# A change to a kernel

A Trainium2 kernel in raw Bass. Each change is traced through the code before it is run; then its result is given, and at the end why.

## The inputs

From the reference program:

~~~python
D_MODEL = 2048
BATCH = 1
SEQ = 256
DEPTH = 2
EPS = 1e-6
M_WIDTH = D_MODEL // 4
M_HEAD_DIM = 128
M_HEADS = M_WIDTH // M_HEAD_DIM
M_CHUNK = 128
M_CONV = 4
S_WIDTH = D_MODEL // 4
S_GROUP = 16
S_GROUPS = S_WIDTH // S_GROUP
S_STATE = 64
S_DT_MIN = 0.001
S_DT_MAX = 0.1
N_WIDTH = D_MODEL - M_WIDTH - S_WIDTH
N_HEAD_DIM = 128
N_HEADS = N_WIDTH // N_HEAD_DIM
N_KV_HEADS = N_HEADS // 4
CMP_BLOCK = 32
CMP_STRIDE = 16
CMP_HIDDEN = N_HEAD_DIM
SLC_BLOCK = 64
SLC_TOPK = 16
WINDOW = 512
Q_BLOCK = 128
ROPE_THETA = 10000.0
NEG_INF = -1e30
FORCED_SCORE = 1e9
D_FF = ((8 * D_MODEL // 3 + 127) // 128) * 128
FFN_CONV = 3
PROJ_SIZES = (2 * M_WIDTH, M_WIDTH, M_WIDTH, M_HEADS, M_HEADS, S_WIDTH, N_WIDTH, 6 * N_KV_HEADS * N_HEAD_DIM, 3 * N_HEADS)
D_PROJ = 4 * M_WIDTH + 2 * M_HEADS + S_WIDTH + N_WIDTH + 6 * N_KV_HEADS * N_HEAD_DIM + 3 * N_HEADS
kernel_name = "hybrid_mlstm_s5_nsa_trunk"
~~~

The reference program's inputs, by name, type and shape:

~~~text
x: float32 [1, 256, 2048]
c: float32 [1, 2048]
positions: int32 [1, 256]
w_ada: float32 [2, 2048, 12288]
b_ada: float32 [2, 12288]
g_pre_mix: float32 [2, 2048]
g_post_mix: float32 [2, 2048]
g_pre_ffn: float32 [2, 2048]
g_post_ffn: float32 [2, 2048]
w_in: float32 [2, 2048, 5152]
w_out: float32 [2, 2048, 2048]
m_conv_w: float32 [2, 4, 1024]
m_conv_b: float32 [2, 1024]
m_i_bias: float32 [2, 4]
m_f_bias: float32 [2, 4]
m_norm_g: float32 [2, 4, 128]
s_lam_re: float32 [2, 32, 64]
s_lam_im: float32 [2, 32, 64]
s_log_dt: float32 [2, 32]
s_b_re: float32 [2, 32, 64, 16]
s_b_im: float32 [2, 32, 64, 16]
s_c_re: float32 [2, 32, 16, 64]
s_c_im: float32 [2, 32, 16, 64]
s_d: float32 [2, 512]
s_w_glu: float32 [2, 512, 512]
s_b_glu: float32 [2, 512]
n_cmp_pos: float32 [2, 2, 32, 128]
n_cmp_w1: float32 [2, 2, 4096, 128]
n_cmp_w2: float32 [2, 2, 128, 128]
f_w_up: float32 [2, 2048, 11008]
f_conv_w: float32 [2, 3, 5504]
f_conv_b: float32 [2, 5504]
f_w_down: float32 [2, 5504, 2048]
~~~

## The kernel

This version passes the check below. Parts that the changes do not touch are left out, as marked.

~~~python
import numpy as np
import concourse.bass as bass
from concourse import mybir
from concourse.alu_op_type import AluOpType as ALU
from contextlib import ExitStack
F32 = mybir.dt.float32
F32R = mybir.dt.float32r
I32 = mybir.dt.int32
BF16 = mybir.dt.bfloat16
ACT = mybir.ActivationFunctionType
AX = mybir.AxisListType
P = 128
D, SEQ, DEPTH = 2048, 256, 2
EPS = 1e-6
KT = D // P
# ... lines 16 to 22 left out
SC = 2 * S_GROUP
SL = 4
# ... lines 25 to 30 left out
CW = 32
CG = P // CW
DFF = ((8 * D // 3 + 127) // 128) * 128
FT = DFF // P
# ... lines 35 to 43 left out
CH = KT * P // 2
# ... lines 45 to 64 left out
C_UP = C_OUT + 2 * KT
C_DOWN = C_UP + 4 * FT
# ... lines 67 to 80 left out
T_O, T_U, T_Q, T_KV, T_QK, T_V = 0, 4, 8, 16, 28, 36
NPROJ = 40
T_KC, T_VC, T_KS, T_VS, T_KW, T_VW = (T_KV + 2 * j for j in range(6))
W_S5 = NPROJ
# ... lines 85 to 92 left out
CMP_TILE, IN_TILE, OUT_TILE, GLU_TILE, MB_TILE = 10, 18, 22, 32, 35
# ... lines 94 to 124 left out
AW = 1024
AU = 6 * D // AW
# ... lines 127 to 142 left out
for _name, _w in (("g_pre_mix", KT), ("g_post_mix", KT), ("g_pre_ffn", KT), ("g_post_ffn", KT), ("m_conv_w", 32),
# ... lines 144 to 152 left out
for _name, _w in (("ident", P), ("ones", P), ("inv_freq", 1), ("half_pi", 1), ("quarter", 1), ("eps", 1), ("magic", 1),
                  ("rot", P), ("mask", 2 * P), ("mask_t", P), ("cmp_mask", TT * NC), ("cmp_valid", TT * NC),
# ... lines 155 to 159 left out
def trunk(nc, x, c_cols, pos, consts, aux_d, ada_d, ada_b, glu_d, stream, out):
    with ExitStack() as ctx:
        def sb(name, shape, dt=F32):
            return ctx.enter_context(nc.sbuf_tensor(name, shape, dt))
        xs = sb("xs", [P, TT, D])
        at_xs = nc.sbuf_base - TT * D * 4
        side = nc.alloc_sbuf_tensor_at("side", [P, TT * D], F32, offset=at_xs, align_bytes=32)
        scratch = sb("scratch", [P, 2 * KT * SEQ])
        at = nc.sbuf_base - 2 * KT * SEQ * 4
        hT = nc.alloc_sbuf_tensor_at("hT", [P, KT, 2, SEQ], F32R, offset=at, align_bytes=32)
        hT_hi, hT_lo = hT[:, :, 0, :], hT[:, :, 1, :]
        mix = sb("mix", [P, NMIX, SEQ])
        mix_lo = nc.alloc_sbuf_tensor_at("mix_lo", [P, KT, SEQ], F32R, offset=nc.sbuf_base - NMIX * SEQ * 4, align_bytes=32)
        ring = sb("ring", [P, RING, CH])
        w_hi = sb("w_hi", [P, SPLIT, CH], F32R)
        at_hi = nc.sbuf_base - SPLIT * CH * 4
        ada_hi = nc.alloc_sbuf_tensor_at("ada_hi", [P, SPLIT * CH], F32, offset=at_hi, align_bytes=32)
        w_lo = sb("w_lo", [P, SPLIT, CH], F32R)
        at_lo = nc.sbuf_base - SPLIT * CH * 4
        ada_lo = nc.alloc_sbuf_tensor_at("ada_lo", [P, SPLIT * CH], F32, offset=at_lo, align_bytes=32)
        x_hi = sb("x_hi", [P, 2, SEQ], F32R)
        cmp_s = nc.alloc_sbuf_tensor_at("cmp_s", [P, 2 * SEQ], F32, offset=nc.sbuf_base - 2 * SEQ * 4, align_bytes=32)
        ff_a = nc.alloc_sbuf_tensor_at("ff_a", [P, 2, SEQ], F32, offset=nc.sbuf_base - 2 * SEQ * 4, align_bytes=32)
# ... lines 183 to 188 stand in the diff
        aux = sb("aux", [P, A_W])
        cst = sb("cst", [P, K_W])
        rope_c = sb("rope_c", [P, SEQ])
        rope_s = sb("rope_s", [P, SEQ])
        mod = sb("mod", [P, 3, KT])
        mod2 = sb("mod2", [P, 3, KT])
        modA = sb("modA", [P, KT])
        gg = sb("gg", [P, KT])
        ada_b_c = sb("ada_b_c", [P, DEPTH * AU * UG])
        fold = sb("fold", [P, CW])
        unit_b = sb("unit_b", [P, P], BF16)
        causal_b = sb("causal_b", [P, P], BF16)
# ... lines 201 to 212 left out
        gt_d = nc.dram_tensor("gate_rows", (DEPTH, 2, D), F32).ap()
# ... lines 214 to 217 left out
        ps = ctx.enter_context(nc.psum_tensor("ps", [P, 8, 512], F32))
# ... lines 219 to 221 left out
        def K(name, a=None, b=None, p=P):
            o, w = K_OFF[name]
            return cst[0:p, o + (a or 0):o + (w if b is None else b)]
        ident, ones = K("ident"), K("ones")
        class Signal:
            def __init__(self, name, per_layer=None):
                self.sem = ctx.enter_context(nc.semaphore(name))
                self.per_layer = per_layer
                self.given = 0
            def by(self, ins, n=1):
                self.given += n
                ins.then_inc(self.sem, n)
                return ins
            def wait(self, eng, l, k):
                eng.wait_ge(self.sem, l * self.per_layer + k)
            def chain(self, eng, l, ins):
                self.by(ins)
                eng.wait_ge(self.sem, self.given)
        def sem(name):
            return ctx.enter_context(nc.semaphore(name))
        cst_in, cst_rest, x_in, c_in, pos_in = sem("cst_in"), sem("cst_rest"), sem("x_in"), sem("c_in"), sem("pos_in")
        aux_in = sem("aux_in")
        ring_full = [sem(f"ring_full{s}") for s in range(RING)]
        ada_full = [sem(f"ada_full{s}") for s in range(ASLOT)]
        out_done = [sem(f"out_done{t}") for t in range(TT)]
        w_used = sem("w_used")
        x_kept, x_back = sem("x_kept"), sem("x_back")
        x_root = sem("x_root")
        gain_in = sem("gain_in")
        hi_ready = sem("hi_ready")
        raw_free = sem("raw_free")
        head_used = sem("head_used")
        head_w_full = [sem(f"head_w_full{s}") for s in range(HS)]
        cmp_full = sem("cmp_full")
        xt_ready, sh_ready = sem("xt_ready"), sem("sh_ready")
        xhi_ready, xlo_ready = sem("xhi_ready"), sem("xlo_ready")
        head_full = [sem(f"head_full{s}") for s in range(HEAD_SLOTS)]
        b_in, bias_tr, bias_ready = sem("b_in"), sem("bias_tr"), sem("bias_ready")
        ada_step, ada_sum = sem("ada_step"), sem("ada_sum")
        mod_ready = sem("mod_ready")
# ... lines 262 to 268 stand in the diff
        dve = Signal("dve")
        act = Signal("act")
        x_ready = Signal("x_ready", 4)
        xn_ready = sem("xn_ready")
        h_tr = Signal("h_tr", 16)
        modA_ready = Signal("modA_ready", 2)
        h_hi = Signal("h_hi", 2 * KT)
        h_tmp = Signal("h_tmp", 2 * (8 - len(H_BY_ACT)))
        h_lo = Signal("h_lo", 16)
        y_done, y_sq = Signal("y_done", 2 * sum(Y_PARTS) - 2), Signal("y_sq", 2 * sum(Y_PARTS))
        half_sq = Signal("half_sq", 2)
# ... lines 280 to 285 stand in the diff
        gate_ev = Signal("gate_ev", 2)
        s5_pd, s5_pa = Signal("s5_pd", 3), Signal("s5_pa", 4)
        s5_turn, s5_tab = Signal("s5_turn", 2), Signal("s5_tab", 2)
        s5_u = Signal("s5_u", 1)
        s5_pow = Signal("s5_pow", UT)
        s5_bt, s5_bt_ev, s5_dd = Signal("s5_bt", 1), Signal("s5_bt_ev", 1), Signal("s5_dd", 1)
        s5_pb = Signal("s5_pb", UT)
        s5_tr, s5_tr_ev = Signal("s5_tr", UT), Signal("s5_tr_ev", UT)
        s5_own, s5_own_ev = Signal("s5_own", UT), Signal("s5_own_ev", UT)
        s5_zero = Signal("s5_zero", 1)
        st_in, st_out, st_own = sem("st_in"), sem("st_out"), sem("st_own")
# ... lines 297 to 319 left out
        ff_tap, ff_conv, ff_gelu, ff_mul = sem("ff_tap"), sem("ff_conv"), sem("ff_gelu"), sem("ff_mul")
        ff_side, ff_sum = sem("ff_side"), sem("ff_sum")
        every = [v for v in list(locals().values()) if isinstance(v, Signal)]
        S5T = mix[:, W_S5:W_S5 + 16, :]
        s5_u2, s5_cos, s5_sin, s5_dec = (
            S5T[:, 4 * i:4 * i + 4, :].rearrange("p a b -> p (a b)").rearrange("p (j n) -> p j n", j=ST) for i in range(4))
        gt_row = mix[:, W_S5 + 4:W_S5 + 12, :].rearrange("p a b -> p (a b)")
# ... lines 327 to 341 left out
        xT = mix[:, W_S5:W_S5 + KT, :]
# ... lines 343 to 345 left out
        def x_out(j):
            k = j % KT - X_TWICE
            if k >= 0:
                return hT[:, KT - X_KEPT // 2 + k // 2, k % 2, :], mix_lo[:, K_OUT[j % KT], :]
            return x_hi[:, j % 2, :], x_lo[:, j % 2, :]
        def y_count(n, t, q):
            return n * TT * Y_PARTS[0] + t * Y_PARTS[n] + q + 1
        def y_wait(eng, l, n, t, q):
            if t == TT - 1 and q == Y_PARTS[n] - 1:
# ... lines 355 to 360 stand in the diff
            return (TT * XN_PARTS + (TT * XN_PARTS - XN_FAR) * joint_count(l, n)) if l or n else 0
        def held(t):
            return mix[:, t:t + 4, :].rearrange("p a b -> p (a b)")
        def head_w(c):
            s = c % HS
            return ring[:, s, :] if s < RING else held((3 * KT // 2, KT // 2, 3 * KT // 4)[s - RING])
        def raw(l, n):
            if l == 0 and n < CMP_HELD:
                return held((W_S5 + 4, W_S5 + 8, W_S5 + 12, KT // 2, 3 * KT // 4)[n])
# ... lines 370 to 374 left out
        def mod_col(u):
            u = u % AU
            m, at = (mod2, (u - 4) * UG) if 4 <= u < 10 else (mod, (u + 2) % AU * UG)
# ... lines 378 to 384 left out
        blk_all = side[:, 0:2 * CB * CW].rearrange("p (v s w) -> p v s w", v=2, s=CB)
# ... lines 386 to 398 left out
        m_dt = [pair(W_S5), hflat[:, 512:1024]]
        m_swb = [pair(W_S5 + 2), hflat[:, 1536:2048]]
# ... lines 401 to 419 left out
        def _(sp):
# ... lines 421 to 423 left out
            def load(l, at, src):
# ... lines 425 to 438 left out
                to = ring[:, s, :]
                if at in RING_RAW[l][R_GLU:]:
                    to = to.rearrange("p (k n) -> p k n", k=4)
                sp.dma_start(to, src).then_inc(ring_full[s], 16)
# ... lines 443 to 508 left out
        def _(pool):
            def wait(sem_, value):
                value = value if isinstance(value, int) else pool.to_reg(value)
                pool.wait_ge(c_in, 16)
                pool.wait_ge(sem_, value)
            def unit(u):
                if not isinstance(u, int):
                    u = nc.s_assert_within(u, 0, DEPTH * AU - 1)
# ... lines 517 to 569 left out
        def _(pe):
# ... lines 571 to 577 left out
            def norm_transposes(l, n):
                for t in range(TT):
                    for b in range(8):
# ... lines 581 to 586 left out
                        for k in range(2):
                            m = pe.transpose(ps[:, b, k * SEQ + t * P:k * SEQ + (t + 1) * P],
                                             xn[:, t, (2 * b + k) * P:(2 * b + k + 1) * P], ident)
                        if t == TT - 1:
                            h_tr.by(m)
            def busy_until_scaled(l, n):
                x_half.wait(pe, l, 2 * n + 1)
                for i in range(9):
                    pe.matmul(ps[:, 0, 0:SEQ], ident, cst[:, 0:SEQ], start=True, stop=True)
# ... lines 596 to 668 left out
            for b in range(4):
                m = pe.matmul(ps[:, b, :], K("ones", p=1), c_row[:, b * 512:(b + 1) * 512], start=True, stop=True)
            m.then_inc(c_spread, 1)
            pe.wait_ge(b_in, 32)
            pe.transpose(ps[:, 4, 0:P], b_row[:, 0:P], ident)
            pe.transpose(ps[:, 4, P:P + 64], b_row[0:64, P:2 * P], K("ident", 0, 64, 64)).then_inc(bias_tr, 1)
# ... lines 675 to 677 left out
            def head_products(k):
                h_hi.wait(pe, 0, k + 1)
                for j in range(HT):
                    c = HG * (k // 2) + j // HW
                    if k % 2 == 0 and j % HW == 0:
                        pe.wait_ge(head_w_full[c % HS], c // HS * 16 + 16)
                    bank, off = head_tile(0, j)
                    o = j % HW * 2 * P + k % 2 * P
                    m = pe.matmul(ps[:, bank, off:off + SEQ], head_w(c)[:, o:o + P], h_f[:, k % HF, :],
                                  start=k == 0 and j % 2 == 0, stop=k == KT - 1 and j % 2 == 1)
                    if k == KT - 1:
                        m.then_inc(w_used, 2)
                    elif k % 2 and j % HW == HW - 1:
# ... lines 691 to 696 stand in the diff
                def s5_b_transposes():
                    pe.wait_ge(cst_rest, 16)
                    pe.wait_ge(aux_in, l * 16 + 16)
                    for part, name in ((0, "s_b_re"), (1, "s_b_im")):
                        for ut in range(UT):
                            m = pe.transpose(ps[:, s5_bank + part, ut * P:(ut + 1) * P], A(name, ut * P, (ut + 1) * P), ident)
                    s5_bt.by(m)
                def s5_in_weights(ut):
                    s5_pb.wait(pe, l, ut + 1)
# ... lines 706 to 712 left out
                    for part in range(2):
                        for q in range(SQ):
                            m = pe.transpose(ps[:, s5_bank + part, q * P:(q + 1) * P],
                                             pw_b[:, part, q, :, :].rearrange("p k c -> p (k c)"), ident)
                    s5_tr.by(m)
                def s5_own_weights(ut):
# ... lines 719 to 726 left out
                    for q in range(SQ):
# ... lines 728 to 733 left out
                        m = pe.matmul(ps[0:SC, own_bank, q * P:q * P + SC], ident[:, qs], s5_skip(ut)[:, qs],
# ... lines 735 to 765 left out
                def compress(i):
# ... lines 767 to 772 left out
                    for j in range(8):
                        pos_i = 8 * qr + j
                        g = pos_i % CG * CW
                        m = pe.matmul(ps[g:g + CW, 5, 0:P], blk_all[:, v, pos_i, :], raw(l, R_CMP + i)[:, j * P:(j + 1) * P],
# ... lines 777 to 790 left out
                def v_tokens(a):
# ... lines 792 to 794 left out
                    for h in range(2):
                        for s in range(2):
                            m = pe.transpose(ps[:, 4, (2 * h + s) * P:(2 * h + s + 1) * P],
                                             mix[:, (T_VS, T_VW)[a] + h, s * P:(s + 1) * P], ident)
                    vt_mm.by(m)
                def m_tokens(ck):
# ... lines 801 to 805 left out
                    for h in range(MH):
                        m = pe.transpose(ps[:, 7, h * P:(h + 1) * P], mix[:, T_V + h, ck * P:(ck + 1) * P], ident)
# ... lines 808 to 821 left out
                def select(bank, r, ck):
# ... lines 823 to 825 left out
                    for h in range(MH):
                        m_last[0] = pe.matmul(ps[:, bank, h * P:(h + 1) * P], K("sel", h * P, (h + 1) * P, 4),
# ... lines 828 to 832 left out
                        m_last[0] = pe.matmul(ps[:, bank, h * P:(h + 1) * P], mix[:, T_QK + 4 + h, ck * P:(ck + 1) * P],
                                              mix[:, T_QK + h, ck * P:(ck + 1) * P], start=True, stop=True)
                def gate_columns():
                    in_ev.wait(pe, l, N_G + 1)
                    for t in range(TT):
                        m = pe.transpose(ps[:, 7, 32 * t:32 * t + 24], sg24[:, t * P:(t + 1) * P], K("ident", 0, 24, 24))
                    sg_mm.by(m)
                def scores(n):
                    g, qt, kind = ITEMS[n]
# ... lines 842 to 848 stand in the diff
                    for h in range(GQ):
                        q = mix[:, T_Q + GQ * g + h, qt * P:(qt + 1) * P]
                        if kind == 0:
                            m = pe.matmul(ps[:, 2, h * 16:h * 16 + NC], q, kcT[:, g * NC:(g + 1) * NC],
                                          start=True, stop=True)
                        else:
                            kt = (T_KS if kind == 1 else T_KW) + g
                            nk = (qt + 1) * P
                            pe.matmul(ps[:, 2 + h // 2, (h % 2) * SEQ:(h % 2) * SEQ + nk], q, mix[:, kt, 0:nk],
                                      start=h % 2 == 0, stop=False)
                            if h % 2:
                                m = pe.matmul(ps[:, 2 + h // 2, :].rearrange("p (c s) -> p c s", c=2)[:, :, qt * P:(qt + 1) * P],
                                              unit_b[:, :], causal_b[:, :].unsqueeze(1).to_broadcast([P, 2, P]),
                                              start=False, stop=True)
                    ns_s.by(m)
                def weights_t(n):
# ... lines 865 to 872 left out
                    for s in range(1 if kind == 0 else qt + 1):
                        for h in range(GQ):
                            if kind == 0:
                                m = pe.transpose(ps[0:NC, 4, h * P:(h + 1) * P], pr[:, n % 2, h, 0:NC], ident)
                            else:
                                m = pe.transpose(ps[:, 4 + s, h * P:(h + 1) * P], pr[:, n % 2, h, s * P:(s + 1) * P], ident)
# ... lines 879 to 902 left out
                for n in range(0 if l else HT, NT):
# ... lines 904 to 936 left out
                        if n == OUT_AT[i]:
                            s5_out(*divmod(i, 3))
                    if n == ITEM_TILE - 2:
                        v_tokens(0)
                    if n == ITEM_TILE:
                        v_tokens(1)
                    if 0 <= n - ITEM_TILE < NI:
                        scores(n - ITEM_TILE)
                    if 0 <= n - ITEM_TILE - 1 < NI:
# ... lines 946 to 951 stand in the diff
                        glu_z.wait(pe, l, 4)
                        mg_d.wait(pe, l, 2)
                        for ck in range(2):
                            pe.transpose(ps[:, 7, 4 * ck:4 * ck + 4], rows(3, ck * P, (ck + 1) * P), K("ident", 0, 4, 4))
                        m_row.wait(pe, l, 1)
                        for ck in range(2):
                            m = pe.transpose(ps[:, 7, 8 + 4 * ck:12 + 4 * ck], rows(0, ck * P, (ck + 1) * P), K("ident", 0, 4, 4))
                        mb_mm.by(m)
                    if n == NT - 2:
                        select(2, 6, 0)
                    if n == NT - 1:
                        mc_a.wait(pe, l, 2)
                        ns_e.wait(pe, l, NI)
# ... lines 965 to 1018 left out
                def m_back(ck, bank):
                    m_h.wait(pe, l, ck + 1)
                    for h in range(MH):
                        m = pe.transpose(ps[:, bank, h * P:(h + 1) * P], m_hb[:, h * P:(h + 1) * P], ident)
                    m_tr.by(m)
                vt_ev.wait(pe, l, 4)
                for h in range(MH):
                    m = pe.transpose(ps[:, 7, h * P:(h + 1) * P], mix[:, T_QK + 4 + h, 0:P], ident)
# ... lines 1027 to 1094 left out
                        m.then_inc(w_used, 1)
                def up(i, k):
                    for col in range(2):
                        c = S_UP + 4 * k + 2 * col
                        wide_proj(l * NS + i * BODY + c, c, (2 * k + col) % FREE,
                                  l * (FREE + 2 * FT) + i * 10 + (2 * k + col + 1))
                first_up()
                for k in range(1, 5):
                    up(0, k)
# ... lines 1104 to 1110 stand in the diff
                    to_tokens(l * NS + i * BODY + c, l * NXS + i * 10 + (X_OUT + k), c, k if peeled else k + 2,
                              (l + 1) * (FREE + 2 * FT) if peeled and k == 0 else None)
                for k in range(10):
                    down(0, k, peeled=True)
                with pe.Fori(1, 4) as i:
                    for k in range(10):
                        down(i, k)
                down(4, 0)
                last_to_tokens(l, (l + 1) * NS - 4, (l + 1) * NXS - 2, NS - 4, FT - 2)
        @block.scalar
        def _(s):
# ... lines 1122 to 1130 left out
            s.activation(ada_b_c[:, :], ps[:, 4, 0:DEPTH * AU * UG], ACT.Copy).then_inc(bias_ready, 1)
# ... lines 1132 to 1136 left out
            for l in range(DEPTH):
                def w_head(c, i=0, used=True, l=l):
# ... lines 1139 to 1142 left out
                    s.activation(w_hi[:, c % SPLIT, :], ring[:, at % RING, :], ACT.Copy).then_inc(hi_ready, 1)
                def x_head(k, t, used=None, flip=0):
# ... lines 1145 to 1147 left out
                    s.activation(x_hi[:, (k + flip) % 2, :], src, ACT.Copy).then_inc(xhi_ready, 1)
                def x_head_out(j):
# ... lines 1150 to 1155 left out
                    s.activation(x_out(j)[0], mtile(K_OUT[j % KT]), ACT.Copy).then_inc(xhi_ready, 1)
                def first_root(t):
                    x_sq.by(s.activation(junk, xs[:, t, :], ACT.Square, accum_out=stat[:, t:t + 1]))
                    x_sq.wait(s, 0, t + 1)
                    rstd.by(s.activation(stat[:, 2 + t:3 + t], stat[:, t:t + 1], ACT.Sqrt, bias=K("eps"), scale=1.0 / D))
                def square_y(n, t, q):
# ... lines 1162 to 1166 left out
                    if q == 0:
                        before = K("eps") if n else half_sum[:, 2 + t:3 + t]
# ... lines 1169 to 1172 left out
                    else:
                        act.chain(s, l, s.activation(col, col, ACT.Identity, bias=before, scale=1.0 / D))
# ... lines 1175 to 1184 left out
                def first_half(t):
# ... lines 1186 to 1190 left out
                    act.chain(s, l, s.activation(half_sum[:, 2 + t:3 + t], half_sum[:, t:t + 1], ACT.Identity,
                                                 bias=K("eps"), scale=1.0 / D))
                def joint(n, ln, c):
                    last = Y_PARTS[n] - 1
                    s.activation(half_sum[:, 7:8], K("eps"), ACT.Sqrt)
# ... lines 1196 to 1216 left out
                def h_evac(n, heads):
                    modA_ready.wait(s, l, n + 1)
                    for b in range(8):
                        if b in heads:
                            w_head(heads[b])
                        h_tr.wait(s, l, 8 * n + b + 1)
                        for k in (2 * b, 2 * b + 1):
                            src = ps[:, b, k % 2 * SEQ:(k % 2 + 1) * SEQ]
                            if b in H_BY_ACT:
                                s.activation(h_t[:, k, :], src, ACT.Identity, bias=modw(n + 1)[:, 1, k:k + 1],
                                             scale=modA[:, k:k + 1])
# ... lines 1228 to 1235 stand in the diff
                if l:
                    h_evac(0, {1: 1, 2: 2, 4: 3})
                def head_scaled(t):
                    s.wait_ge(x_root, t + 1)
                    for i in range(XN_PARTS):
                        part = slice(i * D // XN_PARTS, (i + 1) * D // XN_PARTS)
                        s.activation(xn[:, t, part], xs[:, t, part], ACT.Identity, scale=stat[:, 4 + t:5 + t]).then_inc(xn_ready, 1)
                def head_turned(b):
                    h_tr.wait(s, 0, b + 1)
                    s.activation(xT[:, 2 * b:2 * b + 2, :].rearrange("p a b -> p (a b)"), ps[:, b, :], ACT.Copy
# ... lines 1246 to 1257 left out
                def in_tile(n):
# ... lines 1259 to 1272 left out
                    else:
# ... lines 1274 to 1277 left out
                        if n2 is not None:
                            to = rp_buf(n2)[:, t - ROPE_TILES[n2], :]
# ... lines 1280 to 1283 left out
                            s.activation(to[0:64, :], ps[64:P, bank, off:off + SEQ], ACT.Copy, scale=-scale)
                            s.activation(to[64:P, :], ps[0:64, bank, off:off + SEQ], ACT.Copy, scale=scale)
                        in_ev.by(s.activation(mix[:, t, :], src, ACT.Copy, scale=scale))
                def blocks(kv):
# ... lines 1288 to 1292 left out
                    s.activation(blk_all[:, kv, :, 0:CW:CW - 1], e, ACT.Copy)
                    t = (T_KC, T_VC)[kv]
                    x4 = mix[:, t:t + NKV, :].rearrange("p h (n s) -> p s h n", s=CS)
                    for hf in range(2):
                        b = s.activation(blk[:, kv, hf * CS:(hf + 1) * CS, :, :], x4[:, :, :, hf:hf + NC], ACT.Copy)
                    blk_ready.by(b)
                def tables(n):
                    t = (s5_sin, s5_cos)[n]
                    s5_turn.wait(s, l, n + 1)
                    s5_tab.by(s.activation(t, t, ACT.Sin, scale=-TWO_PI_IN, bias=K("half_pi") if n else 0.0))
                def s5_tokens(k):
                    if k == 0:
                        in_ev.wait(s, l, 4)
                    for q in range(SQ):
                        u = mix[SC * q:SC * (q + 1), T_U:T_U + 4, :].rearrange("p a (n s) -> p a n s", s=SL)
                        m = s.activation(s5_u2[SC * k:SC * (k + 1), q::SQ, :], u[:, :, :, SL - 1 - k], ACT.Copy)
# ... lines 1309 to 1314 left out
                def s5_b_columns():
                    s5_bt.wait(s, l, 1)
                    s.activation(A("s_b_re"), ps[:, s5_bank, :], ACT.Copy)
                    s5_bt_ev.by(s.activation(A("s_b_im"), ps[:, s5_bank + 1, :], ACT.Copy))
# ... lines 1319 to 1324 left out
                def s5_skips():
                    for ut in range(UT):
                        m = s.activation(s5_skip(ut), ident, ACT.Identity, scale=A("s_d", ut, ut + 1))
                    s5_dd.by(m)
                def in_weights(ut):
# ... lines 1330 to 1332 left out
                    s.activation(pw_in[:, 0, :], ps[:, s5_bank, :], ACT.Copy)
                    s5_tr_ev.by(s.activation(pw_in[:, 1, :], ps[:, s5_bank + 1, :], ACT.Copy))
                    s5_tr_ev.wait(s, l, ut + 1)
                    to = slice(ut % 2 * 512, ut % 2 * 512 + 512)
                    s.dma_start(d_in[l, :, ut // 2, :, to].rearrange("r p x -> p r x"), pw_in).then_inc(st_in, 16)
                def out_weights(ut):
# ... lines 1339 to 1341 left out
                    to = slice(ut % 2 * 512, ut % 2 * 512 + 512)
                    for part in range(2):
                        s.dma_start(d_out[l, part, ut // 2, :, to].rearrange("p (j x) -> p j x", j=SQ),
                                    pw_c[:, part, :, 1:SL + 1, :].rearrange("p j k c -> p j (k c)")).then_inc(st_out, 16)
                def own_weights(ut):
# ... lines 1347 to 1352 left out
                    for k in range(SL):
                        n = (k + 1) * SC
                        m = s.activation(pw_own[SC * k:SC * (k + 1), :, P - n:P], src[:, :, 0:n], ACT.Copy)
# ... lines 1356 to 1359 left out
                def s5_gelu(h):
                    raw_used.wait(s, l, R_OUT + 3 * h + 3)
                    y = ps[:, 6 - h, :].rearrange("p (u q n) -> p u q n", u=2, q=SQ)
                    for q in range(SQ):
                        to = mix[SC * q:SC * (q + 1), T_U + 2 * h:T_U + 2 * h + 2, :].rearrange("p a (n s) -> p a n s", s=SL)
                        for k in range(SL):
                            m = s.activation(to[:, :, :, k], y[SC * k:SC * (k + 1), :, q, :], ACT.Gelu_apprx_tanh)
# ... lines 1367 to 1378 left out
                def weights_out(n):
# ... lines 1380 to 1383 left out
                    if kind == 0:
                        ns_pt.by(s.activation(pt[0:NC, 0, :], ps[0:NC, 4, :], ACT.Copy))
                    else:
                        ns_pt.by(s.activation(pt[:, 0:qt + 1, :], ps[:, 4:4 + qt + 1, :], ACT.Copy))
                def heads_out(n):
                    g, qt, kind = ITEMS[n]
                    ns_o.wait(s, l, n + 1)
                    ns_y.by(s.activation(mix[:, T_Q + GQ * g:T_Q + GQ * (g + 1), qt * P:(qt + 1) * P],
                                         ps[:, 6, :].rearrange("p (h t) -> p h t", h=GQ), ACT.Copy))
# ... lines 1393 to 1398 left out
                def compress_part(i):
# ... lines 1400 to 1402 left out
                    ch_p.by(s.activation(cmp_part, ps[:, 5, 0:P], ACT.Copy))
# ... lines 1404 to 1406 left out
                if l == 0:
# ... lines 1408 to 1410 left out
                    for sg in (x_near, x_bias):
                        sg.given += TT
                        s.sem_inc(sg.sem, TT)
# ... lines 1414 to 1441 left out
                for n in range(0 if l else HT, NT):
# ... lines 1443 to 1481 left out
                    if n == N_G + 2:
                        sg_mm.wait(s, l, 1)
                        sg_ev.by(s.activation(gates_t[:, :, :], ps[:, 7, 0:64].rearrange("p (t n) -> p t n", t=2)[:, :, 0:24],
                                              ACT.Copy))
                    if n == CMP_TILE + N_CMP + 2:
                        cc_mm.wait(s, l, 1)
                        cc_ev.by(s.activation(kcT, ps[:, 4, 0:30], ACT.Copy))
                        cc_ev.by(s.activation(vct[:, :, :].rearrange("p h e -> p (h e)"), ps[0:NC, 4, 256:512], ACT.Copy))
# ... lines 1490 to 1492 left out
                    if n in (ITEM_TILE - 2, ITEM_TILE):
# ... lines 1494 to 1496 left out
                        vt_ev.by(s.activation(vtok[:, a, :, :, :].rearrange("p h s e -> p (h s e)"), ps[:, 4, :], ACT.Copy))
# ... lines 1498 to 1500 left out
                        exps(n - ITEM_TILE)
                    if n - ITEM_TILE - 2 in (2, 5, 8, 11):
                        heads_out(n - ITEM_TILE - 2)
                    if n == ITEM_TILE + 1:
                        gate_ev.wait(s, l, 2)
                        act.chain(s, l, s.activation(rows(2), rows(1), ACT.Abs))
                        act.chain(s, l, s.activation(rows(2), rows(2), ACT.Exp, scale=-1.0))
                        mg_a.by(s.activation(rows(2), rows(2), ACT.Ln, bias=1.0))
                    if n == ITEM_TILE + 4:
# ... lines 1510 to 1518 stand in the diff
                            qk_cv.wait(s, l, 4 * i + 4)
                            t = T_QK + 4 * i
                            mc_a.by(s.activation(mix[:, t:t + 4, :], mix[:, t:t + 4, :], ACT.Silu))
                    if GLU_TILE <= n < GLU_TILE + 2:
                        glu_gate(n - GLU_TILE)
                    if n == MB_TILE:
                        mb_mm.wait(s, l, 1)
                        mb_ev.by(s.activation(bcol[:, :, :].rearrange("p c h -> p (c h)"), ps[:, 7, 0:16], ACT.Copy))
                    if n in (NT - 3, NT - 2):
                        ck = n - NT + 3
                        vt_mm.wait(s, l, 3 + ck)
                        vt_ev.by(s.activation(vm[:, ck, :, :].rearrange("p h e -> p (h e)"), ps[:, 7, :], ACT.Copy))
                def piece(j):
                    if j + AHEAD < 2 * KT:
                        w_head(S_OUT + j + AHEAD)
                    if j + 2 < X_OUT:
                        x_head_out(j + 2)
                def m_root(ck, bank):
                    m_inv.wait(s, l, ck + 1)
                    for h in range(MH):
# ... lines 1539 to 1543 left out
                    m_rs.by(s.activation(m_q[ck], m_ssq[ck], ACT.Sqrt, bias=K("eps"), scale=1.0 / HD))
# ... lines 1545 to 1552 left out
                m_cev.by(s.activation(m_C, ps[:, 7, :], ACT.Copy))
                m_cev.by(s.activation(m_n[:, 0:MH], ps[:, 2, 0:MH], ACT.Copy))
# ... lines 1555 to 1583 left out
                def side(i, k, col):
# ... lines 1585 to 1587 left out
                    s.activation((ff_a, ff_u)[col][:, k % 2, :], ps[:, (2 * k + col) % FREE, SEQ:2 * SEQ], ACT.Copy
                                 ).then_inc(ff_side, 1)
                def up(i, k, first=False, last=False):
                    c = S_UP + 4 * k + AHEAD
                    w_head(c, i)
                    if not first:
                        gelu(i, k - 1)
                    w_head(c + 1, i)
                    side(i, k, 0)
                    w_head(c + 2, i)
                    tap(i, k)
# ... lines 1599 to 1604 stand in the diff
                    up(0, k, k == 0)
                with s.Fori(1, 8) as i:
                    for k in range(5):
                        up(i, k)
                for k in range(3):
                    up(8, k, last=k == 2)
# ... lines 1611 to 1617 stand in the diff
                    if last:
                        x_head(k, i * 10 + (k + 2), l * NS + i * BODY + (S_DOWN + 2 * k + 2), 1)
                    w_head(c + 1, i)
                    if not last:
                        x_head(k, i * 10 + (k + 2), l * NS + i * BODY + (S_DOWN + 2 * k + 2), 1)
                for k in range(10):
                    down(0, k)
                gate_spread(1)
                with s.Fori(1, 4) as i:
# ... lines 1627 to 1631 left out
        def _(v):
# ... lines 1633 to 1655 left out
            for g in range(0, P, CW):
                v.tensor_copy(fold[g:g + CW, 0:CW - 1], ident[g:g + CW, g + 1:g + CW]).then_inc(fold_rows, 1)
                v.wait_ge(fold_rows, g // CW + 1)
# ... lines 1659 to 1661 left out
            pro(ts(mix[:, 0, :], mix[:, 0, :], K("inv_freq"), None, ALU.mult, ALU.bypass))
# ... lines 1663 to 1667 left out
            v.sem_inc(mod_ready, HEAD_UNITS)
# ... lines 1669 to 1675 left out
            def ada_finish(u, col):
# ... lines 1677 to 1680 left out
                tt(col, col, b, ALU.add).then_inc(mod_ready, 1)
# ... lines 1682 to 1687 left out
            for l in range(DEPTH):
                step = lambda ins: dve.chain(v, l, ins)
                def scaled(n, t, ln):
                    rstd.wait(v, ln, 4 * n + t + 1)
                    dve.by(v.reciprocal(stat[:, 4 + t:5 + t], stat[:, 2 + t:3 + t]))
                    v.wait_ge(dve.sem, dve.given)
# ... lines 1694 to 1701 left out
                def norm_gain(n, gain, l=l):
                    v.wait_ge(mod_ready, l * AU + (4 if n == 0 else 10))
                    modA_ready.by(stt(modA[:, :], modw(n + 1)[:, 2, :], 1.0, A(gain), ALU.add, ALU.mult))
                def norm_in(n, rests):
                    modA_ready.wait(v, l, n + 1)
                    for b in range(8):
# ... lines 1708 to 1710 left out
                        if b not in H_BY_ACT:
# ... lines 1712 to 1714 left out
                            h_tmp.chain(v, l, w)
# ... lines 1716 to 1721 left out
                def x_rest(k, t, n, flip=0):
                    v.wait_ge(xhi_ready, n + 1)
                    to = (k + flip) % 2
                    tt(x_lo[:, to, :], mtile(t), x_hi[:, to, :].bitcast(F32), ALU.subtract).then_inc(xlo_ready, 1)
# ... lines 1726 to 1773 left out
                def gate_gain(n, gain):
                    gg_ready.by(tt(gg[:, :], modw(n)[:, 0, :], A(gain), ALU.mult))
# ... lines 1776 to 1834 left out
                at_ = K("steps", 0, SN).unsqueeze(1).to_broadcast([P, ST, SN])
# ... lines 1836 to 1913 left out
                def gate_chain():
# ... lines 1915 to 1918 left out
                    for ck in range(2):
                        a, b = ck * P, (ck + 1) * P
                        g = v.tensor_tensor_scan(rows(7, a, b), K("ones", p=4), rows(1, a, b), 0.0, ALU.mult, ALU.add)
# ... lines 1922 to 1941 left out
                def masked(n):
# ... lines 1943 to 1948 left out
                    if kind == 0:
                        s3 = ps[:, 2, 0:64].rearrange("p (h s) -> p h s", h=GQ)[:, :, 0:NC]
                        m3 = K("cmp_mask", qt * NC, (qt + 1) * NC)
# ... lines 1952 to 1955 left out
                def weighted(n):
# ... lines 1957 to 1967 left out
                    if kind == 0:
                        step(tt(p3, p3, w3, ALU.mult))
                        ok = K("cmp_valid", qt * NC, (qt + 1) * NC).unsqueeze(1).to_broadcast([P, GQ, nk])
# ... lines 1971 to 1973 left out
                def m_decay(ck):
# ... lines 1975 to 1978 left out
                    for h in range(MH):
                        hs = slice(h * P, (h + 1) * P)
                        d = stt(m_dt[ck][:, hs], ps[:, 2, hs], bcol[:, ck, h:h + 1], K("mask_t"), ALU.add, ALU.add)
# ... lines 1982 to 1991 left out
                if l == 0:
# ... lines 1993 to 2009 left out
                            head_rest(n // 4 - 2)
                        if n in HEAD_B:
                            s5_weights_b(HEAD_B.index(n))
                        if n in HEAD_C:
                            s5_weights_c(HEAD_C.index(n))
                    head_rest(6)
                    head_rest(7)
                    s5_weights_c(len(HEAD_OWN))
                    h_tmp.given += 8 - len(H_BY_ACT)
# ... lines 2019 to 2026 stand in the diff
                        u = U_IN[l] + j // ACH
                        ada_chunk(u, j % ACH)
                        if j % ACH == ACH - 1:
                            ada_finish(u, mod_col(u))
                    ada_done[0] = n
                for k in range(0 if l else HT - 2, NT):
                    w_rest(2 * k + AHEAD)
                    if N_QK <= k < N_V:
                        qk_conv(k)
# ... lines 2036 to 2043 left out
                    if 0 <= k - ITEM_TILE < NI:
                        masked(k - ITEM_TILE)
                        mixer_ada(min(ada_share(l, k - 1) + (2 if k in (GT_SLOT, GT_SLOT + 2) else 1), ada_share(l, k)))
# ... lines 2047 to 2073 left out
                    if k == GT_SLOT:
                        v.wait_ge(mod_ready, l * AU + 6)
                        gate_gain(0, "g_post_mix")
# ... lines 2077 to 2096 left out
                    for h in range(MH):
                        o = A_OFF["m_norm_g"][0] + h
                        yt = mix[:, T_O + h, ck * P:(ck + 1) * P]
                        d = stt(yt, ps[:, bank, h * P:(h + 1) * P], aux[:, o:o + 1], yt, ALU.mult, ALU.mult)
                    m_out.by(d)
                def piece(j):
                    if j:
                        mixer_ada(ada_done[0] + (ADA_PIECE[l][j - 1] if j <= len(ADA_PIECE[l]) else 0))
                    if j + AHEAD < 2 * KT:
                        w_rest(S_OUT + j + AHEAD)
# ... lines 2107 to 2112 stand in the diff
                m_decay(1)
                m_kt.wait(v, l, 1)
                for h in range(MH):
                    hs = slice(h * P, (h + 1) * P)
                    d = ts(m_kwb[:, hs], ps[:, 7, hs], m_dt[0][:, h * P + P - 1:h * P + P], SCALE, ALU.mult, ALU.mult)
                m_kw.by(d)
                piece(0)
                m_inverse(0, 6)
                piece(1)
# ... lines 2122 to 2167 left out
                def up(i, k, first=False, ada=None, to=modf, at=0, last=False):
                    c = S_UP + 4 * k + AHEAD
                    w_rest(c, i)
                    if not first:
                        gated(i, k - 1)
                    w_rest(c + 1, i)
                    summed(i, k, 0)
                    w_rest(c + 2, i)
                    conv(i, k)
                    if last:
                        x_rest(0, 0, l * NXS + X_OUT, 1)
                    w_rest(c + 3, i)
                    summed(i, k, 1)
                    if ada is not None:
                        u = ada + U_UP[l]
                        if k < 4:
                            for j in range(4 * k, 4 * k + 4):
                                ada_chunk(u, j)
                        else:
                            ada_finish(u, to[:, bass.ds((ada - at) * UG, UG)])
                for k in range(5):
                    up(0, k, k == 0, 0)
                with v.Fori(1, min(N_UP[l], 6)) as i:
                    for k in range(5):
                        up(i, k, False, i)
                if N_UP[l] == 8:
                    with v.Fori(6, 8) as i:
                        for k in range(5):
                            up(i, k, False, i, mod2f, 6)
                else:
# ... lines 2198 to 2209 stand in the diff
                    if last:
                        x_rest(k, i * 10 + (k + 2), l * NXS + i * 10 + (X_OUT + k + 2), 1)
                    w_rest(c + 1, i)
                    if not last:
                        x_rest(k, i * 10 + (k + 2), l * NXS + i * 10 + (X_OUT + k + 2), 1)
                for i in range(4):
                    for k in range(10):
                        down(i, k)
                        for j in range(ACH * N_DOWN[l] * (10 * i + k) // 40, ACH * N_DOWN[l] * (10 * i + k + 1) // 40):
# ... lines 2219 to 2227 left out
        wrong = [(str(sg.sem), sg.given, sg.per_layer) for sg in every if sg.per_layer and sg.given != DEPTH * sg.per_layer]
        assert not wrong, wrong
ROPE_TILES = [T_KC, T_KS, T_KW, T_Q, T_Q + 2, T_Q + 4, T_Q + 6]
# ... lines 2231 to 2240 left out
GT_SLOT = 33
def _columns(a, n):
    return a.reshape(a.shape[0], n, P).transpose(0, 2, 1)
def _weights(i):
# ... lines 2245 to 2261 left out
    up = out[:, C_UP:C_DOWN].reshape(DEPTH, FT, 2, 2, P, CH)
    for branch in range(2):
        up[:, :, branch] = columns(i["f_w_up"], branch * DFF, FT).reshape(DEPTH, FT, 2, P, CH)
    out[:, C_DOWN:] = rows(i["f_w_down"], FT)
    return out.reshape(DEPTH * CHUNKS, P, CH)
def _params(i):
# ... lines 2268 to 2271 left out
    for n in ("g_pre_mix", "g_post_mix", "g_pre_ffn", "g_post_ffn"):
# ... lines 2273 to 2296 left out
def _constants():
# ... lines 2298 to 2302 left out
    put("ident", np.eye(P))
# ... lines 2304 to 2308 left out
    put("mask", np.concatenate([np.zeros((P, P)), np.where(r[None] <= r[:, None], 0.0, NEG)], 1))
# ... lines 2310 to 2345 left out
~~~

## The check

Each version is built for the chip and then run in the instruction-level simulator with its race detector on. The run must end, and the outputs must be finite and agree with the reference within bounds. A version can fail by a data race, a semaphore race, a deadlock, NaN or inf, wrong values, a read of memory that it has not written, or a refusal by the build. The simulator fills memory that was never written with NaN and refuses most reads of bytes that still belong to an earlier tile. The race detector takes semaphore waits and drains, with what follows from them, as order. Queue order serves between TensorE's matmuls and transposes, except in the row-tile case below; on another engine it does not order a compute instruction's write after an earlier compute instruction's read, whatever the distance. It also counts as data races, when nothing orders them, two engines on one PSUM bank and 32-partition quadrant, reads included; two matmuls from different row tiles of one tiling mode into one bank and quadrant; and two Pool instructions in which different Q7 cores both read or both write the same 16 partitions, the cores being counted from each operand's start partition. A wait on an engine's compute instruction covers its earlier compute instructions. Most reads of SBUF or PSUM bytes last written under another tensor's name are refused, padding included.

## Change 1, to the kernel above

~~~diff
--- before.py
+++ after.py
@@ -183,6 +183,7 @@
         posi = nc.alloc_sbuf_tensor_at("posi", [P, SEQ], I32, offset=nc.sbuf_base - 2 * SEQ * 4, align_bytes=32)
         x_lo = sb("x_lo", [P, 2, SEQ], F32R)
         ff_u = nc.alloc_sbuf_tensor_at("ff_u", [P, 2, SEQ], F32, offset=nc.sbuf_base - 2 * SEQ * 4, align_bytes=32)
+        gg_rows = nc.alloc_sbuf_tensor_at("gg_rows", [KT, P], F32, offset=nc.sbuf_base - 2 * SEQ * 4, align_bytes=32)
         sg24 = nc.alloc_sbuf_tensor_at("sg24", [3 * NH, SEQ], F32, offset=nc.sbuf_base - 2 * SEQ * 4, align_bytes=32)
         ada_w = sb("ada_w", [P, ASLOT, AW])
         cs_row = sb("cs_row", [P, D])
@@ -262,7 +263,6 @@
         c_spread = sem("c_spread")
         cs_ready, rope_dve, rope_act = sem("cs_ready"), sem("rope_dve"), sem("rope_act")
         fold_rows = sem("fold_rows")
-        causal_ready = sem("causal_ready")
         raw_used = Signal("raw_used", NRAW)
         x_sq = Signal("x_sq", 4)
         rstd = Signal("rstd", 8)
@@ -280,6 +280,7 @@
         x_half, x_near, x_bias = Signal("x_half", 4), Signal("x_near", 4), Signal("x_bias", 4)
         xn_far, far_root = sem("xn_far"), sem("far_root")
         gg_ready = Signal("gg_ready", 2)
+        gg_turned = Signal("gg_turned", 2)
         gt_out, gt_in = sem("gt_out"), sem("gt_in")
         in_ev = Signal("in_ev", NT)
         qk_cv = Signal("qk_cv", 8)
@@ -355,6 +356,8 @@
                 eng.wait_ge(w_used, l * NS + (S_UP if n == 0 else NS))
             else:
                 y_done.wait(eng, l, y_count(n, t, q) - n)
+        def gate_rows_at(n):
+            return ps[0:KT, 5, 0:P] if n else ps[0:KT, (GT_SLOT + 2) % 2, SEQ:SEQ + P]
         def joint_count(l, n):
             return 2 * l + n - 1
         def xn_count(l, n):
@@ -691,6 +694,9 @@
                         m.then_inc(head_used, 1)
             for l in range(DEPTH):
                 s5_bank = 2 if l else 6
+                def gate_turned(n):
+                    gg_ready.wait(pe, l, n + 1)
+                    gg_turned.by(pe.transpose(gate_rows_at(n), gg[:, :], ident))
                 if l:
                     busy_until_scaled(l - 1, 1)
                     norm_transposes(l, 0)
@@ -842,7 +848,7 @@
                     if n:
                         ns_e.wait(pe, l, n)
                     else:
-                        pe.wait_ge(causal_ready, 2)
+                        pe.wait_ge(fold_rows, P // CW + 2)
                         s5_bv.wait(pe, l, 2)
                         cc_ev.wait(pe, l, 2)
                         rp_d.wait(pe, l, 7)
@@ -946,6 +952,8 @@
                         weights_t(n - ITEM_TILE - 1)
                     if 0 <= n - ITEM_TILE - 2 < NI:
                         weighted_sum(n - ITEM_TILE - 2)
+                    if n == GT_SLOT + 2:
+                        gate_turned(0)
                     if GLU_TILE <= n < GLU_TILE + 2:
                         glu(n - GLU_TILE)
                     if n == MB_TILE:
@@ -1104,7 +1112,9 @@
                 with pe.Fori(1, 8) as i:
                     for k in range(5):
                         up(i, k)
-                for k in range(3):
+                up(8, 0)
+                gate_turned(1)
+                for k in range(1, 3):
                     up(8, k)
                 def down(i, k, peeled=False):
                     c = S_DOWN + 2 * k
@@ -1228,8 +1238,10 @@
                             h_hi.by(s.activation(hT_hi[:, k, :], src, ACT.Identity, bias=modw(n + 1)[:, 1, k:k + 1],
                                                  scale=modA[:, k:k + 1]))
                 def gate_row(n):
-                    gg_ready.wait(s, l, n + 1)
-                    s.dma_start(gt_d[l, n, :].rearrange("(k p) -> p k", p=P), gg[:, :], allow_slow_non_contiguous=True).then_inc(gt_out, 16)
+                    to = mix[0:KT, W_S5 + 3, 0:P] if n else gg_rows[:, :]
+                    gg_turned.wait(s, l, n + 1)
+                    act.chain(s, l, s.activation(to, gate_rows_at(n), ACT.Copy))
+                    s.dma_start(gt_d[l, n, :].rearrange("(k p) -> k p", p=P), to).then_inc(gt_out, 16)
                 def gate_spread(n):
                     s.wait_ge(gt_out, (2 * l + n + 1) * 16)
                     s.dma_start(gt_row, gt_d[l, n, :].partition_broadcast(P)).then_inc(gt_in, 16)
@@ -1510,9 +1522,9 @@
                         mg_d.wait(s, l, 2)
                         m_row.by(s.activation(rows(0), rows(5), ACT.Exp, scale=-1.0))
                         m_row.by(s.activation(rows(2, P), rows(4, P), ACT.Exp, scale=-1.0, bias=rcol[:, 0:1]))
-                    if n == GT_SLOT + 1:
+                    if n == GT_SLOT + 2:
                         gate_row(0)
-                    if n == GT_SLOT + 3:
+                    if n == GT_SLOT + 4:
                         gate_spread(0)
                     if n == N_V + 2:
                         for i in range(2):
@@ -1599,6 +1611,7 @@
                     if last:
                         s.wait_ge(ff_mul, (l + 1) * (FREE + FT) - 1)
                         x_head(0, 0, flip=1)
+                        gate_row(1)
                     w_head(c + 3, i)
                     side(i, k, 1)
                 for k in range(5):
@@ -1611,7 +1624,6 @@
                 gelu(8, 2)
                 x_head(1, 1, flip=1)
                 s.wait_ge(ff_mul, (l + 1) * (FREE + FT))
-                gate_row(1)
                 def down(i, k, last=False):
                     c = S_DOWN + 2 * k + AHEAD
                     w_head(c, i)
@@ -2019,8 +2031,8 @@
                     v.sem_inc(h_tmp.sem, 8 - len(H_BY_ACT))
                 if l == 0:
                     v.wait_ge(cst_rest, 16)
-                    v.tensor_copy(unit_b[:, :], ident).then_inc(causal_ready, 1)
-                    v.tensor_copy(causal_b[:, :], K("mask", P, 2 * P)).then_inc(causal_ready, 1)
+                    v.tensor_copy(unit_b[:, :], ident).then_inc(fold_rows, 1)
+                    v.tensor_copy(causal_b[:, :], K("mask", P, 2 * P)).then_inc(fold_rows, 1)
                 ada_done = [0]
                 def mixer_ada(n):
                     for j in range(ada_done[0], n):
@@ -2107,6 +2119,7 @@
                     if j + 2 < X_OUT:
                         x_rest_out(j + 2)
                 ns_y.wait(v, l, 4)
+                v.wait_ge(gt_out, (2 * l + 1) * 16)
                 for j in range(2):
                     x_rest(j, K_OUT[j], l * NXS + j)
                 m_weights(0, 3)
@@ -2198,12 +2211,13 @@
                     with v.Fori(N_UP[l], 8) as i:
                         for k in range(5):
                             up(i, k)
+                v.wait_ge(mod_ready, (l + 1) * AU)
+                gate_gain(1, "g_post_ffn")
                 for k in range(3):
                     up(8, k, last=k == 2)
                 gated(8, 2)
                 v.wait_ge(ff_mul, (l + 1) * (FREE + FT))
                 x_rest(1, 1, l * NXS + X_OUT + 1, 1)
-                gate_gain(1, "g_post_ffn")
                 def down(i, k, last=False):
                     c = S_DOWN + 2 * k + AHEAD
                     w_rest(c, i)
~~~

### Trace

1. Diff in order.
- `gg_rows` [16,128] F32 takes the bytes of `x_lo`, `ff_u` and `sg24`.
- `causal_ready` goes; its two increments move to `fold_rows`.
- `gg_turned` is new, two per layer.
- `gate_rows_at`: bank 5, columns 0:128 for n=1; bank `(33+2)%2` = 1, columns 256:384 for n=0; partitions 0 to 15.
- PE: `gate_turned(0)` in loop trip 35, `gate_turned(1)` after `up(8, 0)`.
- ACT: `gate_row` now waits `gg_turned`, copies PSUM to SBUF, then sends 16 rows of 512 B. `gate_row(0)` moves from trip 34 to 35, `gate_spread(0)` from 36 to 37, `gate_row(1)` into `up(8,2)`.
- DVE: waits `gt_out` before the first `x_rest`; `gate_gain(1)` moves before `up(8,0)` behind `mod_ready >= (l+1)*AU`.

2. `fold_rows`. The prologue loop gives 4 increments (g = 0, 32, 64, 96) with self-waits 1 to 4. Two more follow on the same engine, so PE's `P // CW + 2` = 6 needs all of them. Both bf16 tiles are covered.

3. Counts of `gg_turned`. Each layer calls `gate_turned(0)` and `gate_turned(1)`, so given = 4 = DEPTH*2, and the final assertion holds. ACT's waits are 1, 2, 3, 4.

4. Operands. The transpose takes `gg` [128,16] and F32 `ident` [128,128] and writes [16,128] F32 into one bank, which is legal. ACT reads PSUM partitions 0:16 and writes SBUF. The DMA touches SBUF and DRAM only. `(k p) -> k p` against rows k and columns p stores element k*128+p = gg[p,k], the old layout.

5. `gg_rows` lifetime. Could `sg24` still be in use? ACT waits `sg_mm` in trip N_G+2, and the transposes that read `sg24` signal it. The next user of the bytes is `x_lo` through `x_rest(j, K_OUT[j], ...)`. DVE first waits `gt_out >= (2l+1)*16`, which is 16 in layer 0 and 48 in layer 1, so the DMA has finished reading. The DMA reads exactly the bytes ACT wrote under this name, and `act.chain` waits for the copy first.

6. `mix[0:KT, W_S5+3, 0:P]` is tile 43. FT = 43, so hidden tiles would be 0 to 42, `mix_lo` covers 0 to 15 and `gt_row` covers 44 to 51. Tile 43 lies between. Its next use is `s5_u2` of the following layer, after ACT's `gate_spread(1)` has waited `gt_out`. The left-out FFN temporaries cannot be checked.

7. `gate_gain(1)` moved earlier: are its modulation units ready? `mod_col` puts units 10 and 11 of a layer at columns 0 and 8 of `mod`. The up loop writes `to[:, (ada-at)*UG]` from column 0, so i=0 and i=1 are those units. Both finish well before `up(8,0)`. The DVE wait 12 or 24 is then met by earlier work, so no hang follows.

8. `gg` overwrite. Before `gate_gain(1)`, DVE has passed `gt_out`, which follows ACT's wait on `gg_turned`. In layer 1 `gate_gain(0)` follows `summed(8,2,1)`, which apparently depends on `ff_side`, issued after ACT's `gate_row(1)`. That is ordered.

9. Bank 5 for n=1. The bank expression `(2*k+col)%FREE` repeats every 10, which fits FREE = 5 and banks 0 to 4. The down phase needs bank 5 later: does ACT's copy finish first? ACT runs `gate_row(1)` with `act.chain`'s wait, then `side(i, k, 1)`, which raises `ff_side`. DVE sums after it, and PE's first `to_tokens` carries the count `(l+1)*(FREE+2*FT)`, the full number of freed projections. The chain closes, as far as the printed lines show. PE's `gate_turned(1)` needs only `gg_ready`, issued by DVE before `up(8,0)`, so no cycle appears.

10. Bank 1 for n=0. Side work in this loop elsewhere uses banks 2 to 7; banks 0 and 1 appear to serve the projection tiles by parity, with the items on 2 to 6. The bank rule line for tile 35 is left out, but `gate_rows_at` itself uses trip parity and the upper half, which fits a tile 35 in bank 1, columns 0:256. Disjoint columns give no protection: the Trainium skill's PSUM page makes the unit bank and 32-partition quadrant, and both touch quadrant 0.

11. What orders the transpose against ACT's evacuation of tile 35, `in_ev.by(s.activation(mix[:, t, :], src, ...))`? `gate_turned(0)` waits only `gg_ready >= 1` (or 3), raised by DVE in trip 33. Earlier waits in PE trip 35: `scores(35-ITEM_TILE)` waits `ns_e` for the item before, exponentiated in ACT trip 34. `weighted_sum` handles an item two trips old, whose weights ACT copies earlier as well. None of these printed waits reaches ACT's trip 35. If PE projects tile 35 first, ACT may read bank 1 while PE writes it.

12. The other end: ACT's `gate_row(0)` copy reads bank 1 after `exps(35-ITEM_TILE)`. PE's tile 37 would reuse bank 1. An `in_ev` wait for tile 35 covers only the evacuation, which would sit before the copy, and PE trip 36's `ns_e` wait covers the exps, again before the copy. `gg_turned` runs from PE to ACT and returns nothing. A weight wait (on a chunk made after the copy) could still order it; those lines are left out.

13. Trip 37 for `gate_spread(0)`: ACT waits a DMA issued in trip 35. No cycle appears, and `gt_row` is written later than before.

14. Weighing. Counts, aliases, layout, bank 5 and the early gain hold. The riskiest access is the transpose into bank 1, shared with projection tiles and ACT reads, with no printed wait between. The exact placement of `in_tile` and the projection is unseen, so a pass stays possible, but the forecast is a PSUM bank race between TensorE and ScalarE.

Verdict before the run: it fails with a data race (chance of passing: 42 in 100).

### Result

The version failed with a data race.

~~~text
PsumBankConflict: PSUM bank conflict (core 0): PE WRITE(ps) and the earlier Activation READ(ps) both use PSUM bank 1, partitions 0-31, and nothing orders them: the earlier instruction is Activation instruction #371 and engine PE is only synchronized with Activation instructions through #369.
Prior Instruction I-12117 : ACT Activation wait:S[w_used]>=72 out=[dt.float32@mix_set+9728:[[14336, 128], [1, 256]]] in=[dt.float32@ps_set+512:[[4096, 128], [1, 256]], 0, 1, 0] func=ActivationFunctionType.Copy  update:S[in_ev]++1
Current Instruction I-3847 :  PE Matmult wait:S[gg_ready]>=1 out=[dt.float32@ps_set+768:[[4096, 16], [1, 128]]] in=[dt.float32@cst_set:[[1601, 128], [1, 128]], dt.float32@gg_set:[[16, 128], [1, 16]]] start_tensor_calc=True stop_tensor_calc=True is_transpose=True tile_size=(128, 32) tile_position=(0, 0)  update:S[gg_turned]++1
~~~

## Trying a fix

Step 11 found this fault. The ACT read of bank 1 behind `w_used` 72 is the evacuation of tile 35, #371; PE's transpose waits only `gg_ready` and is ordered through #369. Step 12's return path is missing too, so a repair supplies both ends.

~~~diff
--- before.py
+++ after.py
@@ -281,5 +281,5 @@
         xn_far, far_root = sem("xn_far"), sem("far_root")
         gg_ready = Signal("gg_ready", 2)
-        gg_turned = Signal("gg_turned", 2)
+        gg_turned = Signal("gg_turned", 3)
         gt_out, gt_in = sem("gt_out"), sem("gt_in")
         in_ev = Signal("in_ev", NT)
@@ -954,5 +954,7 @@
                         weighted_sum(n - ITEM_TILE - 2)
                     if n == GT_SLOT + 2:
+                        in_ev.wait(pe, l, GT_SLOT + 3)
                         gate_turned(0)
+                        gg_turned.wait(pe, l, 2)
                     if GLU_TILE <= n < GLU_TILE + 2:
                         glu(n - GLU_TILE)
@@ -1240,6 +1242,11 @@
                 def gate_row(n):
                     to = mix[0:KT, W_S5 + 3, 0:P] if n else gg_rows[:, :]
-                    gg_turned.wait(s, l, n + 1)
-                    act.chain(s, l, s.activation(to, gate_rows_at(n), ACT.Copy))
+                    gg_turned.wait(s, l, 2 * n + 1)
+                    m = s.activation(to, gate_rows_at(n), ACT.Copy)
+                    if n:
+                        act.chain(s, l, m)
+                    else:
+                        gg_turned.by(m)
+                        gg_turned.wait(s, l, 2)
                     s.dma_start(gt_d[l, n, :].rearrange("(k p) -> k p", p=P), to).then_inc(gt_out, 16)
                 def gate_spread(n):
~~~

`in_ev` at 36 covers tile 35's evacuation, which the message shows as already run while ACT's gate copy still needs the transpose, so that wait closes no cycle. The second count of `gg_turned` holds PE until the copy has left bank 1, and no semaphore is added. Each layer gives three increments, each after the wait for the one before. The risks are a left-out ACT wait on later PE work, and left-out users of bank 5 or tile 43. Chance of passing: 77 in 100.

The patched version passed the check.

The `in_ev` wait alone orders PE's reported write after the evacuation of tile 35; the second wait orders PE's later work after ACT's copy. The pass shows that the two together close the reported conflict without a cycle; the patched version was not run on a chip. It cures the fault and keeps the change whole. In trip 35 PE now waits until ACT has evacuated tile 35 and, after the transpose, until ACT has copied the gate rows. "Step 12's return path is missing too" is a guess at left-out weight waits: no run tested the second wait alone, so its need is unproven.

## Why change 1 failed

The deciding rule is the check's, and the Trainium skill's PSUM page agrees: a TensorE write and a ScalarE read in one bank and quadrant collide even at disjoint columns, with a hardware error and mostly wrong read data. Before the change `gate_row` sent `gg` from SBUF by DMA, so PE made no gate-row write in bank 1 in that trip. A chip would be harmed whenever the two overlap; not run.

The trace in hindsight. The forecast was right. Step 11 decided it, with step 10 supplying the bank and quadrant. The message settles the doubt about which tile's evacuation reads bank 1, columns 0:256. Step 12's second fault, the later reuse of bank 1 against ACT's copy, is neither shown nor excluded by the message; the patched version orders it whatever the left-out weight waits do, since PE waits for the copy before it goes on. Steps 3 and 5 hold: the count and the life of `gg_rows`. Steps 6, 9, 10, 11 and 12 rested partly on left-out lines: the FFN temporaries, `FREE`, the projection's placement, `ITEM_TILE` and the weight waits.

To carry over. When a change adds a TensorE write in unused columns of a PSUM bank, find what orders it, before or after, against every other engine's read or write of that bank and quadrant, including the evacuation of the product written in the same loop trip.
